# A change to a kernel

A Trainium2 kernel in raw Bass. Each change is traced through the code before it is run; then its result is given, and at the end why.

## The inputs

From the reference program:

~~~python
D_MODEL = 1024
BATCH = 1
SEQ = 256
DEPTH = 1
NORM_EPS = 1e-6
N_BRANCHES = 4
BRANCH_WIDTH = 512
D_FF = 4 * D_MODEL
Q_BLOCK = 128
DN_HEADS = 4
DN_HEAD_DIM = 128
DN_CONV = 4
DN_CHUNK = 64
MLA_HEADS = 4
MLA_Q_RANK = 256
MLA_KV_RANK = 128
MLA_NOPE = 128
MLA_ROPE = 64
MLA_V = 128
MLA_QK_DIM = MLA_NOPE + MLA_ROPE
ROPE_THETA = 10000.0
SG_GROUPS = 4
SG_GROUP_DIM = 128
SG_CHUNK = 128
FOX_HEADS = 4
FOX_HEAD_DIM = 128
IN_SPLITS = (
    3 * DN_HEADS * DN_HEAD_DIM,
    DN_HEADS * DN_HEAD_DIM,
    DN_HEADS,
    DN_HEADS,
    MLA_Q_RANK,
    MLA_KV_RANK,
    MLA_ROPE,
    SG_GROUPS * SG_GROUP_DIM,
    SG_GROUPS * SG_GROUP_DIM,
    3 * FOX_HEADS * FOX_HEAD_DIM,
    FOX_HEADS,
    N_BRANCHES * D_MODEL,
)
D_IN = sum(IN_SPLITS)
DEPTH_2 = 2
PLE_DIM = 256
N_EVEN = (DEPTH_2 + 1) // 2
N_ODD = DEPTH_2 // 2
SSD_HEADS = 16
SSD_HEAD_DIM = 64
SSD_INNER = SSD_HEADS * SSD_HEAD_DIM
SSD_GROUPS = 2
SSD_HPG = SSD_HEADS // SSD_GROUPS
SSD_STATE = 128
def setup_inputs(seed=0):
    out = dict(first_inputs(seed))
    for name, value in second_inputs(seed + 1).items():
        if name != "x":
            out[name + "_2"] = value
    return out
def setup_inputs(seed=0):
    import zlib
    import numpy as np
    out = dict(_drawn_inputs(seed))
    spreads = {}
    factors = {'mla_q_norm_g': 5.233,
     'mla_kv_norm_g': 3.37,
     'mla_qk_q_g': 5.053,
     'mla_qk_k_g': 5.242,
     'fox_q_norm_g': 4.035,
     'fox_k_norm_g': 4.323,
     'ssd_conv_b_2': 8.0,
     'ssd_d_2': 47.886,
     'ssd_norm_w_2': 200.0,
     'b_qkv_2': 8.0,
     'attn_sinks_2': 8.0,
     'b_o_2': 5.099,
     'b_ple_gate_2': 8.0,
     'dn_a_log': 32.6,
     'sg_v_norm_g': 3.476,
     'dn_dt_bias': 8.0,
     'dn_out_norm_g': 3.189}
    for name, (base, spread) in spreads.items():
        noise = np.random.default_rng([zlib.crc32(name.encode()), seed]).standard_normal(out[name].shape)
        drawn = base * np.exp(spread * noise) if base else spread * noise
        out[name] = jnp.asarray(drawn.astype(out[name].dtype))
    for name, factor in factors.items():
        out[name] = (out[name] * factor).astype(out[name].dtype)
    return out
~~~

## The kernel

This version passes the check below. Parts that the changes do not touch are left out, as marked.

~~~python
from contextlib import ExitStack
import numpy as np
import concourse.bass as bass
from concourse import mybir
F32 = mybir.dt.float32
F32R = mybir.dt.float32r
I32 = mybir.dt.int32
ACT = mybir.ActivationFunctionType
ALU = mybir.AluOpType
AX_X = mybir.AxisListType.X
P = 128
TOK = 256
NT = TOK // P
D = 1024
KD = D // P
BANK = 512
NEG = -1.0e30
DN_H = 4
DH = 128
W = 512
MLA_QR, MLA_KVR, NOPE, ROPE = 256, 128, 128, 64
QK = NOPE + ROPE
DFF = 4096
IN_SIZES = (3 * W, W, DN_H, DN_H, MLA_QR, MLA_KVR, ROPE, W, W, 3 * W, DN_H, 4 * D)
(O_DN, O_Z, O_A, O_B, O_CQ, O_CKV, O_KR, O_SU, O_SV, O_FOX, O_FF, O_GATE) = (
    [sum(IN_SIZES[:i]) for i in range(len(IN_SIZES))])
ABC = O_SU - O_A
SSD_H, SSD_D, SSD_N, SSD_G = 16, 64, 128, 2
XBC = SSD_H * SSD_D + 2 * SSD_G * SSD_N
DFF2 = ((8 * D + 3 * 256 - 1) // (3 * 256)) * 256
KF2 = DFF2 // P
PLE = 256
AH, AKV, AD = 16, 4, 64
M_XBC, M_DT, M_B = D, D + XBC, D + XBC + SSD_H
M_C, M_H = M_B + D, M_B + 2 * D
ALPHA = 4 ** 0.25
ZA, ZB = 336, 344
UK = 2
RAW = 5
SPLIT = 6
APART = 4
AHEAD = SPLIT - 1
# ... lines 43 to 49 stand in the diff
def pieces(c0, width):
    if width == ABC + DN_H:
        return (c0, ABC), (O_FF, DN_H)
    if width == SSD_H + ZA:
        return (c0, SSD_H), (0, ZA)
    return ((c0, width),)
def gemm_plan():
    g = []
    for j, n in enumerate(("dq", "dk", "dv")):
        g.append((n, "w_in", KD, O_DN + j * W, W, "F"))
    g.append(("abc", "w_in", KD, O_A, ABC + DN_H, "T"))
    g.append(("z", "w_in", KD, O_Z, W, "T"))
    for j, n in enumerate(("fq", "fk", "fv")):
        g.append((n, "w_in", KD, O_FOX + j * W, W, "T"))
    g.append(("sv", "w_in", KD, O_SV, W, "T"))
    g.append(("su", "w_in", KD, O_SU, W, "F"))
    def gates(i):
        for c in range(2):
            g.append((f"gate{i}_{c}", "w_in", KD, O_GATE + i * D + c * W, W, "T"))
    def branch(i):
        for c in range(2):
            g.append((f"br{i}_{c}", f"w_branch{i}", 4, c * W, W, "T"))
    gates(0)
    branch(0)
    for j in range(2):
        g.append((f"uq{j}", "mla_w_uq", 2, j * 2 * QK, 2 * QK, "T"))
    for j in range(2):
        g.append((f"ukv{j}", "mla_w_ukv", 1, j * W, W, "T"))
    for i in (2, 1, 3):
        gates(i)
        branch(i)
    for c in range(2):
        g.append((f"wo{c}", "w_out", KD, c * W, W, "T"))
    for c in range(DFF // HW):
        g.append((f"f1_{c}", "w_ff1", KD, c * HW, HW, "B"))
    for c in range(2):
        g.append((f"f2_{c}", "w_ff2", DFF // P, c * W, W, "M"))
    for c in range(3):
        if c == 2:
            g.append(("dt", "w_in_mix", KD, M_DT, SSD_H + ZA, "T"))
        g.append((f"xbc{c}", "w_in_mix", KD, M_XBC + c * W, W, "F"))
    for c in range(2):
        g.append((f"mz{c}", "w_in_mix", KD, ZA + c * ZB, ZB, "T"))
    for c in range(2):
        for n, o in (("sc", M_C), ("sh", M_H), ("sb", M_B)):
            g.append((f"{n}{c}", "w_in_mix", KD, o + c * W, W, "F"))
    for part, k0 in (("a", KD), ("b", 0)):
        for c in range(2):
            g.append((f"mo{c}{part}", "w_out_mix", KD, c * W, W, "T", k0))
    for i in range(2):
        if i == 1:
            for part, k0 in (("a", 0), ("", 4)):
                g.append((f"aq0{part}", "w_qkv", 4, 0, W, "F", k0))
                g.append((f"ak{part}", "w_qkv", 4, D, AKV * AD, "F", k0))
            g.append(("av", "w_qkv", KD, D + AKV * AD, AKV * AD, "T"))
            g.append(("aq1", "w_qkv", KD, W, W, "F"))
            for part, k0, kt in (("a", 0, 2), ("b", 2, 2), ("c", 4, 4)):
                for c in range(2):
                    g.append((f"ao{c}{part}", "w_o", kt, c * W, W, "T", k0))
        for c in range(2):
            g.append((f"pw{i}_{c}", f"w_ple{i}", 2, c * W, W, "T"))
        for c in range(DFF2 // HW):
            g.append((f"fg{i}_{c}", f"w_gate{i}", KD, c * HW, HW, "B"))
            g.append((f"fu{i}_{c}", f"w_up{i}", KD, c * HW, HW, "B"))
        for c in range(2):
            g.append((f"fd{i}_{c}", f"w_down{i}", KF2, c * W, W, "M"))
        for c in range(2):
            g.append((f"pg{i}_{c}", f"w_pgate{i}", KD, c * W, W, "T"))
    chunks, units, left = {}, [], [0, 0]
    for n, (name, w, kt, c0, width, mode, *k0) in enumerate(g):
        if mode == "M":
            mixed = MIXED[name[:-2]]
            if c0 == 0:
                units += [(w, UK * p, UK, col, W) for p in range(mixed) for col in (0, W)]
            units += [(w, UK * p, UK, c0, W) for p in range(mixed, kt // UK)]
            left[n % 2] += 1
            chunks[name] = (n, len(units) - kt // UK, len(units), kt, width, "T", left[n % 2])
# ... lines 127 to 130 left out
        if name not in PARTIAL:
            left[n % 2] += 1
        chunks[name] = (n, first, len(units), kt, width, mode, left[n % 2])
# ... lines 134 to 190 left out
def build(nc, a, out):
# ... lines 192 to 198 left out
    with ctx:
# ... lines 200 to 203 left out
        raw = sb("raw", [P, RAW, UK, BANK])
        whi = sb("whi", [P, SPLIT, UK, BANK], F32R)
        wlo = sb("wlo", [P, SPLIT, UK, BANK], F32R)
        X = sb("X", [P, NT, D])
# ... lines 208 to 215 left out
        ss = sb("ss", [P, 16])
        rs = sb("rs", [P, 16])
# ... lines 218 to 264 left out
        merged = sb("merged", [P, NT, D], where=m1)
# ... lines 266 to 307 left out
        f1q = sb("f1q", [P, NT, D], where=m2)
        fShi = sb("fShi", [P, len(SUMS["f2"]), 4, P], F32R, m2)
        fSlo = sb("fSlo", [P, len(SUMS["f2"]), 4, P], F32R, m2)
# ... lines 311 to 321 left out
        xdt = sb("xdt", [P, NT, D], where=m3a)
# ... lines 323 to 326 left out
        lnr = sb("lnr", [P, 5, D])
# ... lines 328 to 332 left out
        zz = sb("zz", [P, NT, D], where=m3)
        yd = sb("yd", [P, NT, D], where=m3)
# ... lines 335 to 337 left out
        xe = sb("xe", [P, D], where=m3)
        hst = sb("hst", [P, D], where=m3)
# ... lines 340 to 351 left out
        hShi = sb("hShi", [P, len(SUMS["fd0"]), 4, P], F32R, m4)
        hSlo = sb("hSlo", [P, len(SUMS["fd0"]), 4, P], F32R, m4)
# ... lines 354 to 362 left out
        bo = sb("bo", [P, D], where=m5)
# ... lines 364 to 386 left out
        names = """p0_in f_rows x_in x1_in id_in r_in c_in k_in w_hi w_lo w_used evac0 evac1 t_pe t_hi t_lo rstd rs_turned g_in g_col cols dn_sqh dn_sql
# ... lines 388 to 393 left out
        S = {n: sem(n) for n in names}
        s_raw = [sem(f"s_raw{i}") for i in range(RAW)]
# ... lines 396 to 398 left out
        arrived, per_slot = [], [0] * RAW
        for u, (w, k, nk, c0, width) in enumerate(units):
            per_slot[u % RAW] += len(pieces(c0, width))
            arrived.append(per_slot[u % RAW])
        def piece(buf, u):
            _, _, nk, _, width = units[u]
            slot = buf[:, u % (RAW if buf is raw else SPLIT)]
            if nk > UK:
                slot = slot.rearrange("p u (h w) -> p (u h) w", w=width)
            return slot[:, 0:nk, 0:width]
        wshi, wslo = (XT[:, i].rearrange("p k t -> p (k t)").rearrange("p (j n) -> p j n", n=BANK) for i in range(2))
        f1sum = f1q[:].rearrange("p t d -> p (t d)").rearrange("p (j n) -> p j n", n=BANK)
        sums_of = {"f2": (f1sum, fShi, fSlo), "fd0": (hsum, hShi, hSlo), "fd1": (hsum, hShi, hSlo)}
        tokens_free = {"f2": f"f1_{DFF // HW - 1}", "fd0": f"fu0_{DFF2 // HW - 1}", "fd1": f"fu1_{DFF2 // HW - 1}"}
        def pair_units(stage, p):
            _, first, end, _, _, _, _ = chunks[f"{stage}_0"]
            at = end - (end - first - MIXED[stage]) - 2 * MIXED[stage] + 2 * p
            return at, at + 1
        own_lows = {stage: range(pair_units(stage, SUMS[stage][0])[0], pair_units(stage, MIXED[stage])[0])
                    for stage in MIXED}
        sum_rights = {pair_units(stage, p)[1]: (stage, s) for stage in MIXED for s, p in enumerate(SUMS[stage])}
        def landed(name):
            return chunks[name][2]
        def begun(name, n):
            return chunks[name][1] + n
        def branch_tiles(i):
            at = 4 * (0, 0, 1, 1)[i]
            return slice(at, at + 4)
        def accT(name):
            n, _, _, _, w, _, _ = chunks[name]
            return acc[:, n % 2, :, 0:w]
        def accF(name):
            n, _, _, _, w, _, _ = chunks[name]
            return acc[:, n % 2].rearrange("p b (f t) -> p (b f) t", t=TOK)[:, 0:w // P, :]
        def accB(name, part):
            n, _, _, _, w, _, _ = chunks[name]
            return acc[:, n % 2, 0:w // P, part * TOK:(part + 1) * TOK]
        f1s = pm[:, 3, :].rearrange("p (f t) -> p f t", t=TOK)
        hm = pm[:, 3, :].rearrange("p (f t) -> p f t", t=TOK)
        def last_gate(j):
            if j == 0:
                return accT("pg1_1")[:, 0]
            return acc[:, (chunks["pg1_1"][0] + j - 1) % 2, 1, (j - 1) * HW:j * HW]
        GATES = (0, 2, 1, 3)
        def row_bank(hb):
            return (0, 1, 3)[hb % 3]
        def scores(st):
            return pm[:, 2 * (st % 2):2 * (st % 2) + 2, 0:3 * P]
        def scores_sinks(st):
            return pm[:, 2 * (st % 2):2 * (st % 2) + 2, 0:3 * P + 2]
        def heads_tiles(br, st):
            at = branch_tiles((1, 3)[st // 2]).start + 2 * (st % 2)
            return br[:, at:at + 2, :].rearrange("p a b -> p (a b)")
        def score_side(st, i):
            at = 3 * P + 8 * i
            return pm[:, 2 * (st % 2), at:at + 4].rearrange("p (h j) -> p h j", h=2)
        FILLED = [begun("aq1", 1), begun("aq1", 2), begun("ao0a", 0), begun("ao1a", 0), begun("ao0b", 0),
                  begun("ao1b", 0), begun("ao0c", 0), begun("ao0c", 1)]
        def diag(j):
            return slice(64 * j, 64 * j + 64)
        def own(first, j):
            return pm[diag(j), first:first + 2, :].rearrange("p a (k s) -> p (a k) s", s=P)[:, :, diag(j)]
        def by_tile(ap):
            return ap.rearrange("p (k s) -> p k s", s=64)
        def level_end(s):
            return begun("fv", s + 2) if s < 3 else begun("sv", s - 2)
        block = ctx.enter_context(nc.Block())
        @block.sync
        def _(sp_):
            sp_.dma_start(X[:, 0, :], a["x"][0:P, :]).then_inc(S["x_in"], 16)
            sp_.dma_start(X[:, 1, :], a["x"][P:2 * P, :]).then_inc(S["x1_in"], 16)
            for u, (w, k, nk, c0, width) in enumerate(units):
                if u == 5:
                    sp_.dma_start(rowsA[KD:n_a, :], a["rows_a"][KD:n_a, :]).then_inc(S["r_in"], 16)
                    sp_.dma_start(rowsB[0:n_b, :], a["rows_b"]).then_inc(S["r_in"], 16)
                    sp_.dma_start(posi[:], a["positions"]).then_inc(S["p0_in"], 16)
                    sp_.dma_start(ct[:, HEAD_COLS:], a["consts"][:, HEAD_COLS:]).then_inc(S["k_in"], 16)
# ... lines 476 to 482 stand in the diff
                    sp_.dma_start(piece(raw, u)[:, :, at:at + n], src).then_inc(s_raw[u % RAW], 16)
                    at += n
            rows_out = out.rearrange("(t p) d -> p t d", p=P)
            sp_.wait_ge(S["x_end"], 3)
            sp_.dma_start(rows_out[:, :, 0:W], X[:, :, 0:W]).then_inc(S["out_done"], 16)
            for j, (t, at, n) in enumerate(((0, W, W), (1, W, HW), (1, W + HW, HW))):
                sp_.wait_ge(S["x_end"], 4 + j)
                sp_.dma_start(rows_out[:, t, at:at + n], X[:, t, at:at + n]).then_inc(S["out_done"], 16)
            sp_.wait_ge(S["out_done"], 64)
        @block.gpsimd
        def _(pool):
            nc.gpsimd.memset(still[:], 1.0).then_inc(S["still"], 1)
            for u, (w, k, nk, c0, width) in enumerate(units):
                if u in (begun("fg1_4", 0), begun("fg1_5", 0)):
                    t = int(u == begun("fg1_5", 0))
                    pool.wait_ge(S["t_pe"], turns["x7"][0] + 4)
                    pool.wait_ge(S["ln_in"], 16 * 5 * 2)
                    nc.gpsimd.tensor_tensor(X[:, t, :], X[:, t, :], lnr[:, 1, :], ALU.add).then_inc(S["x7_b"], 1)
                if any(u in own for own in own_lows.values()):
                    continue
                if u - 1 in [own[-1] for own in own_lows.values()]:
                    pool.wait_ge(S["w_lo"], u)
                pool.wait_ge(S["w_hi"], u + 1)
                nc.gpsimd.tensor_tensor(piece(wlo, u), piece(raw, u), piece(whi, u).bitcast(F32),
                                        ALU.subtract).then_inc(S["w_lo"], 1)
        @block.scalar
        def _(act):
            seq = [0]
            def link(ins):
                seq[0] += 1
                ins.then_inc(S["act_seq"], 1)
                act.wait_ge(S["act_seq"], seq[0])
            def fn(out_, in_, func, **k):
                return nc.scalar.activation(out_, in_, func, **k)
            def logs():
                nc.scalar.preload_act_table_set("natural_log_exp_and_others")
            split = [0]
            def high_halves(until):
                while split[0] < min(until, len(units)):
                    u = split[0]
                    w, k, nk, c0, width = units[u]
                    act.wait_ge(s_raw[u % RAW], 16 * arrived[u])
                    if u >= SPLIT:
                        act.wait_ge(S["w_used"], u - SPLIT + 1)
                    if u in sum_rights:
                        fn(piece(whi, u)[:, 1, :], piece(raw, u)[:, 1, :], ACT.Copy).then_inc(S["w_hi"], 1)
                    else:
                        fn(piece(whi, u), piece(raw, u), ACT.Copy).then_inc(S["w_hi"], 1)
                    split[0] += 1
                    if u - 1 in sum_rights:
                        sum_highs(*sum_rights[u - 1])
            def sum_highs(stage, s):
                g, wsum = SUM_FIRST[stage] + s, sums_of[stage][0]
                if s == 0:
                    act.wait_ge(S["w_used"], landed(tokens_free[stage]))
                for part in range(2):
                    if s:
                        act.wait_ge(S["u_used"], 2 * g - 1 + part)
                    act.wait_ge(S["u_sum"], 2 * g + part + 1)
                    fn(wshi[:, 2 * part:2 * part + 2, :], wsum[:, 2 * part:2 * part + 2, :], ACT.Copy)\
                        .then_inc(S["u_hi"], 1)
            def ready(name):
                high_halves(landed(name) + AHEAD)
                act.wait_ge(S["w_used"], landed(name))
            def leave(name, out_, func=ACT.Copy):
                ready(name)
                view = accF(name) if chunks[name][5] == "F" else accT(name)
                fn(out_, view, func).then_inc(evac_at(name)[0], 1)
            def turn(name, hi, gain=None, first=0, stop=None):
                g0, n, nf = turns[name]
                for g in range(first, n if stop is None else stop):
                    k = min(2, nf - 2 * g)
                    act.wait_ge(S["t_pe"], g0 + g + 1)
                    bank = pm[:, (g0 + g) % 4, 0:k * TOK].rearrange("p (f t) -> p f t", t=TOK)
                    if gain is None:
# ... lines 558 to 562 left out
            def turn_half(name, hi, t, h, bias=None):
# ... lines 564 to 566 left out
                if bias is None:
# ... lines 568 to 575 left out
            def rstd(out_, in_, n, eps, k=1):
# ... lines 577 to 582 left out
            fn(XN1[:, 0, :], X[:, 0, :], ACT.Square, accum_out=ss[:, 0:1])
# ... lines 584 to 591 left out
            link(fn(XN1[:, 1, :], X[:, 1, :], ACT.Square, accum_out=ss[:, 1:2]))
            act.wait_ge(S["id_in"], 16)
            rstd(rs[:, 0:NT], ss[:, 0:NT], D, eps6).then_inc(S["rstd"], 1)
# ... lines 595 to 648 left out
            fn(merged[:], fx[:, :, 0:D], ACT.Square).then_inc(S["f_sq"], 1)
# ... lines 650 to 685 left out
            rstd(rs[:, 0:8], ss[:, 0:8], DH, eps6).then_inc(S["dn_orn"], 1)
# ... lines 687 to 718 left out
            for i in range(2):
                act.wait_ge(S["m_ss"], i + 1)
                rstd(rs[:, 8 * i:8 * i + 8], ss[:, 8 * i:8 * i + 8], QK, eps6).then_inc(S["m_rn"], 1)
# ... lines 722 to 788 left out
            for t in range(NT):
                last = fn(f1q[:, t, :], X[:, t, :], ACT.Square, accum_out=ss[:, t:t + 1])
            link(last)
            rstd(rs[:, 0:NT], ss[:, 0:NT], D, eps6).then_inc(S["rstd"], 1)
# ... lines 793 to 838 left out
            leave("mz1", zz[:, :, ZA + ZB:D], ACT.Silu)
            logs()
            def squares(b):
                act.wait_ge(S["b_yd"], b + 1)
                t, cols = b // 2, slice((b % 2) * W, (b % 2 + 1) * W)
                return fn((xe, hst)[t][:, cols], yd[:, t, cols], ACT.Square, accum_out=ss[:, b:b + 1])
# ... lines 845 to 855 left out
            rstd(rs[:, 0:4], ss[:, 0:4], W, eps5).then_inc(S["y_ss"], 1)
# ... lines 857 to 871 left out
            def layer_norm(n, t):
                act.wait_ge(S["ln_sum"], 2 * n + t + 1)
                rstd(rs[:, t:t + 1], moments[:, t, 1:2], 1, eps5).then_inc(S["ln_rs"], 1)
# ... lines 875 to 989 left out
        def _(v):
            seq = [0]
            V = nc.vector
            def link(ins):
                seq[0] += 1
                ins.then_inc(S["dve_seq"], 1)
                v.wait_ge(S["dve_seq"], seq[0])
            def turn(name, hi, lo, gain=None, first=0, stop=None):
                g0, n, nf = turns[name]
                for g in range(first, n if stop is None else stop):
# ... lines 1000 to 1002 left out
                    if gain is None:
# ... lines 1004 to 1011 left out
            def turn_half(name, hi, lo, t, h, bias=None):
# ... lines 1013 to 1015 left out
                if bias is None:
# ... lines 1017 to 1035 left out
            def half_variance(first, n, sums, count, eps, sign=1.0):
                return V.tensor_scalar(rv[:, first:first + n], sums, -0.5 * sign / count, -0.5 * sign * eps, ALU.mult, ALU.add)
            def refine_columns(first, n, sign=1.0):
                cols = [slice(c, c + 1) for c in range(first, first + n)]
                for c in cols:
                    last = V.tensor_scalar(rw[:, c], rv[:, c], rs[:, c], rs[:, c], ALU.mult, ALU.mult)
                link(last)
                for c in cols:
                    last = V.tensor_scalar(rs[:, c], rw[:, c], 1.5 * sign, rs[:, c], ALU.add, ALU.mult)
                link(last)
# ... lines 1046 to 1070 left out
            v.wait_ge(S["rstd"], 1)
            sums, z = acc[:, 1, 1, 0:NT], acc[:, 1, 1, NT:2 * NT]
            link(V.tensor_scalar(sums, ss[:, 0:NT], -0.5 / D, -0.5e-6, ALU.mult, ALU.add))
            for t in range(NT):
                last = V.tensor_scalar(z[:, t:t + 1], sums[:, t:t + 1], rs[:, t:t + 1], rs[:, t:t + 1], ALU.mult, ALU.mult)
            link(last)
            for t in range(NT):
                last = V.tensor_scalar(rs[:, t:t + 1], z[:, t:t + 1], 1.5, rs[:, t:t + 1], ALU.add, ALU.mult)
# ... lines 1079 to 1251 left out
            for n in range(4):
# ... lines 1253 to 1265 left out
                if n == 0:
                    V.tensor_copy(d_s, pm[:, 3, :]).then_inc(S["sc_s"], 1)
                    v.wait_ge(S["f_rn"], 1)
                    V.tensor_tensor(fx[:, :, 0:D].rearrange("p t (k d) -> p t k d", d=DH),
                                    fx[:, :, 0:D].rearrange("p t (k d) -> p t k d", d=DH),
# ... lines 1271 to 1289 left out
            V.tensor_reduce(ss[:, 0:8], d_osq.rearrange("p (k s) -> p k s", s=P), AX_X, ALU.add)\
                .then_inc(S["dn_oss"], 1)
            v.wait_ge(S["dn_oss"], 1)
            link(variance(scratch(3, 8), ss[:, 0:8], DH, 1e-6))
            v.wait_ge(S["dn_orn"], 1)
            link(refine(rs[:, 0:8], rs[:, 0:8], scratch(3, 8), scratch(3, 8, 16)))
            o_acc = pm[:, 1:3, :].rearrange("p a (h s) -> p (a h) s", s=P)
            link(V.tensor_tensor(o_acc, o_acc, rs[:, 0:8].unsqueeze(2).to_broadcast([P, 8, P]), ALU.mult))
# ... lines 1298 to 1342 left out
            for i in range(2):
                v.wait_ge(S["m_sqs"], i + 1)
                V.tensor_reduce(ss[:, 8 * i:8 * i + 8], msq[:].rearrange("p (k d) -> p k d", d=QK), AX_X, ALU.add)\
# ... lines 1346 to 1350 left out
                r8 = rs[:, 8 * i:8 * i + 8]
                link(variance(scratch(3, 8), ss[:, 8 * i:8 * i + 8], QK, 1e-6))
# ... lines 1353 to 1367 left out
                V.tensor_tensor(rt[:, 1], x2, sin, ALU.mult)
                V.tensor_tensor(ro[:, 1], x2, cos, ALU.mult)
                link(V.tensor_tensor(rt[:, 3], x1, sin, ALU.mult))
                V.tensor_tensor(mqR[:, i, :, :, 0:32], ro[:, 0], rt[:, 1], ALU.subtract)
                V.tensor_tensor(mqR[:, i, :, :, 32:ROPE], ro[:, 1], rt[:, 3], ALU.add)
                V.tensor_tensor(q8[:, :, 0:NOPE], n8[:, :, 0:NOPE], g8[:, :, 0:NOPE], ALU.mult)\
                    .then_inc(S["m_rope"], 1)
            causal = span("causal0", "causal1").unsqueeze(1).to_broadcast([P, 2, 3 * P])
            def masked1(st):
                sc, neg = scores(st), attn_neg2[:, st % 2, 0:2]
                scale, add = (QK ** -0.5, causal) if st < 2 else (DH ** -0.5, fD[:, 2 * st - 4:2 * st - 2])
                v.wait_ge(S["a_sc"], st + 1)
                link(V.scalar_tensor_tensor(out=sc, in0=sc, scalar=scale, in1=add, op0=ALU.mult, op1=ALU.add))
                V.tensor_reduce(neg[:, :, 0:1], sc[:, :, 0:P], AX_X, ALU.max, negate=True)
                V.tensor_reduce(neg[:, :, 1:2], sc[:, :, P:3 * P], AX_X, ALU.max, negate=True).then_inc(S["a_s"], 1)
            def weighted1(st):
                sc, total, inv = scores(st), attn_sum2[:, st % 2, 0:2], attn_inv2[:, st % 2, 0:2]
                v.wait_ge(S["a_e"], st + 1)
                link(V.reciprocal(inv, total))
                V.tensor_tensor(pS[:, st % 2, :, 0:P], sc[:, :, 0:P], inv[:, :, 0:1].to_broadcast([P, 2, P]), ALU.mult)
                V.tensor_tensor(pS[:, st % 2, :, P:3 * P], sc[:, :, P:3 * P],
                                inv[:, :, 1:2].to_broadcast([P, 2, 2 * P]), ALU.mult).then_inc(S["a_p"], 1)
            def output_low1(st):
                v.wait_ge(S["a_hi"], st + 1)
                V.tensor_tensor(heads_tiles(BRlo, st), pm[:, 2 * (st % 2), :], heads_tiles(BRhi, st).bitcast(F32),
                                ALU.subtract).then_inc(S["a_lo"], 1)
            merge(2, 0)
            masked1(0)
            masked1(1)
            weighted1(0)
            weighted1(1)
            output_low1(0)
            output_low1(1)
            masked1(2)
            merge(2, 1)
            masked1(3)
            weighted1(2)
            weighted1(3)
            output_low1(2)
            output_low1(3)
            merge(1, 0)
            merge(1, 1)
            merge(3, 0)
            turn("merged", XThi, XTlo, stop=2)
            merge(3, 1)
            turn("merged", XThi, XTlo, first=2)
            def added(name, c):
                v.wait_ge(S["w_used"], landed(name))
                x = X[:, :, c * W:(c + 1) * W]
                V.tensor_tensor(x, accT(name), x, ALU.add).then_inc(evac_at(name)[0], 1)
            added("wo0", 0)
            turn("x2", XThi, XTlo, lambda f: acol("norm2_g", f), stop=2)
            added("wo1", 1)
            turn("x2", XThi, XTlo, lambda f: acol("norm2_g", f), first=2)
            def token_sums(stage, c, bank):
                s = SUMS[stage].index(c)
                _, hi, lo = sums_of[stage]
                t4 = bank.rearrange("p f t -> p (f t)").rearrange("p (j t) -> p j t", t=P)
                s4 = pm[:, s % 2, :].rearrange("p (j t) -> p j t", t=P)
                spare = f1r if stage == "f2" else sg
                a11, a21, s2 = spare[:, 0, 0:P], spare[:, 0, P:2 * P], spare[:, 1, 0:P]
                link(V.tensor_copy(spare[:, 0, :], bank[:, 0, :]))
                link(V.tensor_tensor(s4[:, 0:2, :], t4[:, 0:4:3, :], a21.unsqueeze(1).to_broadcast([P, 2, P]),
                                     ALU.subtract))
                for o in (s2, s4[:, 2, :]):
                    last = V.scalar_tensor_tensor(out=o, in0=s4[:, 1, :], scalar=-1.0, in1=a11,
                                                  op0=ALU.mult, op1=ALU.subtract)
                link(last)
                link(V.tensor_tensor(s4[:, 3, :], t4[:, 2, :], s2, ALU.add))
                return hi[:, s], lo[:, s], s4
            def split_sums(hi, lo, s4):
                link(V.tensor_copy(hi, s4))
                V.tensor_tensor(lo, s4, hi.bitcast(F32), ALU.subtract).then_inc(S["x_sum"], 1)
            def low_half(u, rows=slice(0, UK)):
# ... lines 1442 to 1448 stand in the diff
                    left, right = pair_units(stage, p)
# ... lines 1450 to 1457 stand in the diff
                    b11, b21, b12, b22 = (piece(raw, u)[:, i, :] for u in (left, right) for i in range(UK))
                    V.tensor_tensor(wsum[:, 0, :], b11, b12, ALU.add)
                    link(V.tensor_tensor(wsum[:, 1, :], b12, b22, ALU.add))
# ... lines 1461 to 1467 stand in the diff
                        at = slice(2 * part, 2 * part + 2)
# ... lines 1469 to 1493 stand in the diff
                return V.scalar_tensor_tensor(out=x, in0=pm[:, bank, :], scalar=r, in1=x, op0=ALU.mult,
                                              op1=ALU.add)
            def fold(into):
                for t, c in ((0, 0), (1, 0), (0, 1), (1, 1)):
                    last = into(t, c, 0)
                link(last)
                for t, c in ((1, 0), (0, 1), (1, 1)):
                    last = into(t, c, 1)
                link(last)
                into(1, 0, 2)
                into(0, 1, 3)
                link(into(1, 1, 2))
                return into(1, 1, 3)
            fold(folded)
            def scaled(name, c):
                v.wait_ge(S["w_used"], landed(name))
                for t in range(NT):
                    x = X[:, t, c * W:(c + 1) * W]
                    last = V.scalar_tensor_tensor(out=x, in0=accT(name)[:, t], scalar=rs[:, 8 + t:9 + t], in1=x,
                                                  op0=ALU.mult, op1=ALU.add)
                last.then_inc(evac_at(name)[0], 1)
            scaled("f2_0", 0)
            turn("x3", XThi, XTlo, stop=2)
            scaled("f2_1", 1)
            turn("x3", XThi, XTlo, first=2)
            def per_head(col):
                return col.unsqueeze(col.ndim).to_broadcast(list(col.shape) + [SSD_D])
            def by_head(ap):
                return ap.rearrange("p (h d) -> p h d", d=SSD_D)
            for j in range(3):
                v.wait_ge(S["w_used"], landed(f"xbc{j}"))
                for back in range(4):
                    for f in range(4 * j, 4 * j + 4):
                        w, x = bcol("ssd_conv_w", 12 * (3 - back) + f), accF(f"xbc{j}")[:, f % 4, 0:TOK - back]
                        if back == 0:
                            last = V.tensor_scalar(xbcT[:, f, :], x, w, bcol("ssd_conv_b", f), ALU.mult, ALU.add)
                        else:
                            last = V.scalar_tensor_tensor(out=xbcT[:, f, back:], in0=x, scalar=w,
                                                          in1=xbcT[:, f, back:], op0=ALU.mult, op1=ALU.add)
                    if back < 3:
                        link(last)
                last.then_inc(evac_at(f"xbc{j}")[0], 1)
                if j == 1:
                    turn("p0", PThi, PTlo)
                    v.wait_ge(S["w_used"], landed("dt"))
                    gd = accT("dt")[:, :, 0:SSD_H]
                    link(V.tensor_tensor(gd, gd, headv("ssd_dt_bias").unsqueeze(1).to_broadcast([P, NT, SSD_H]),
                                         ALU.add))
                    link(V.tensor_copy(logit[:], gd))
                    V.scalar_tensor_tensor(out=sp_y[:], in0=gd, scalar=-1.0, in1=logit[:], op0=ALU.mult,
                                           op1=ALU.max).then_inc(S["dt_in"], 1)
                    v.wait_ge(S["s_xs"], 1)
                    for t in range(NT):
                        V.tensor_tensor(by_head(yd[:, t, :]),
                                        by_head(pm[:, 2 * t:2 * t + 2, :].rearrange("p a b -> p (a b)")),
                                        per_head(headv("ssd_d")), ALU.mult)
                    v.wait_ge(S["dt_e"], 1)
                    softplus = softplus_tail(logit[:], sp_y[:], SSD_H,
                                             acc[:, chunks["dt"][0] % 2, 0, SSD_H + ZA:BANK], 0, 32)
                    V.tensor_copy(dtv[:], softplus)
                    V.scalar_tensor_tensor(out=da[:], in0=softplus, scalar=-1.0,
                                           in1=ea2[:].unsqueeze(1).to_broadcast([P, NT, SSD_H]),
                                           op0=ALU.mult, op1=ALU.mult).then_inc(S["dt_done"], 1)
            v.wait_ge(S["dt_done"], 1)
            for t in range(NT):
                x = by_head(pm[:, 2 * t:2 * t + 2, :].rearrange("p a b -> p (a b)"))
                V.tensor_tensor(by_head(xdt[:, t, :]), x, per_head(dtv[:, t, :]), ALU.mult).then_inc(S["s_xd"], 1)
            v.wait_ge(S["s_cb"], 1)
            V.tensor_tensor(cbm[:], pm[:, 2, :].rearrange("p (k s) -> p k s", s=P),
                            con("tri").unsqueeze(1).to_broadcast([P, 4, P]), ALU.mult)
            v.wait_ge(S["s_ac"], 1)
            sums = pm[:, 3, 2 * P:2 * P + 3 * SSD_H].rearrange("p (k h) -> p k h", k=3)
            link(V.tensor_copy(acs[:, 0:2, :], sums[:, 0:2, :]))
            V.tensor_tensor(acs[:, 2, :], sums[:, 2, :], acs[:, 0, :], ALU.subtract).then_inc(S["s_acc"], 1)
# ... lines 1568 to 1640 left out
            link(half_variance(0, 4, ss[:, 0:4], W, 1e-5))
            refine_columns(0, 4)
            y4 = yd[:].rearrange("p t (g d) -> p (t g) d", g=2)
            for k in range(4):
                last = V.tensor_scalar(y4[:, k, :], y4[:, k, :], rs[:, k:k + 1], None, ALU.mult)
# ... lines 1646 to 1664 left out
            def scaled(at, turned, t, c):
                cols = slice(c * W, (c + 1) * W)
                V.scalar_tensor_tensor(out=X[:, t, cols], in0=staged(turned, t, c), scalar=rs[:, t:t + 1],
                                       in1=lnr[:, at + 1, cols], op0=ALU.mult, op1=ALU.add).then_inc(S["xh"], 1)
            def first_half(n, at, turned, t):
                v.wait_ge(S["ln_sum"], 2 * n + t + 1)
                link(half_variance(t, 1, moments[:, t, 1:2], 1, 1e-5))
# ... lines 1672 to 1674 left out
                refine_columns(t, 1)
# ... lines 1676 to 1715 left out
            def feed_forward(i):
                for c in range(DFF2 // HW):
# ... lines 1718 to 1734 left out
                    made = token_sums(f"fd{i}", c, hm) if c in SUMS[f"fd{i}"] else None
                    V.tensor_tensor(Hlo[:, 2 * c:2 * c + 2, :], hm, Hhi[:, 2 * c:2 * c + 2, :].bitcast(F32),
                                    ALU.subtract).then_inc(S["h_lo"], 1)
                    if made:
                        split_sums(*made)
                mixed_lows(f"fd{i}")
# ... lines 1741 to 1827 left out
            def layer_norm_by_tile():
                def moments_of(t):
                    summed(2, "x7", t)
                    v.wait_ge(S["ln_sum"], 2 * 2 + t + 1)
                    link(half_variance(t, 1, moments[:, t, 1:2], 1, 1e-5, -1.0))
                def root(t):
                    v.wait_ge(S["ln_rs"], 2 * 2 + t + 1)
                    refine_columns(t, 1, -1.0)
                def unbiased(t, c):
                    cols = slice(c * W, (c + 1) * W)
                    v.wait_ge(S["x7_c"], 2 * t + c + 1)
                    V.scalar_tensor_tensor(out=X[:, t, cols], in0=staged("x7", t, c), scalar=rs[:, t:t + 1],
# ... lines 1840 to 1872 left out
        def _(pe):
            T = nc.tensor
            def turn(name, src, first=0, stop=None):
                g0, n, nf = turns[name]
                for g in range(first, n if stop is None else stop):
# ... lines 1878 to 1897 left out
            def enter(name):
                n, _, _, _, _, _, left = chunks[name]
                before = left - 1 if name not in PARTIAL else left
# ... lines 1901 to 1913 left out
            def tiles_apart(name, hi, lo, half, between={}, apart=APART, ready=None):
                n, first, end, kt, width, mode, left = chunks[name]
                if end - first == apart:
                    enter(name)
                for t in range(NT):
                    for u in range(end - apart, end):
                        if (t, u - end + apart) in between:
                            between[t, u - end + apart]()
                        if ready is not None:
                            pe.wait_ge(*ready(t, u - first))
                        if t == 0:
                            pe.wait_ge(S["w_lo"], u + 1)
# ... lines 1926 to 1930 left out
            def units_B(name, us, ready):
                n, first, _, kt, width, _, _ = chunks[name]
                for u in us:
                    pe.wait_ge(S["w_hi"], u + 1)
                    for i in range(units[u][2]):
                        k = 2 * UK * (u - first) + i
                        if ready is not None and i % UK == 0:
# ... lines 1938 to 1941 left out
                for u in us:
                    pe.wait_ge(S["w_lo"], u + 1)
# ... lines 1944 to 1951 left out
            def product(name, hi, lo, start=0, stop=None, ready=None, used=1):
                n, first, end, kt, width, mode, left = chunks[name]
# ... lines 1954 to 1956 left out
                us = range(first + start, end if stop is None else first + stop)
# ... lines 1958 to 1962 left out
                for u in us:
                    pe.wait_ge(S["w_lo"], u + 1)
                    for i in range(units[u][2]):
                        k = STEP[mode] * (u - first) + i
                        if ready is not None and i % UK == 0:
# ... lines 1968 to 2031 left out
            def low_part(j):
                pe.wait_ge(S["w_lo"], first_dq + j + 1)
# ... lines 2034 to 2040 left out
            for t in range(NT):
                last = row_of(acc[:, 1, 0, t * P:(t + 1) * P], rs[:, t:t + 1])
# ... lines 2043 to 2108 left out
            def half(name, hi, lo, u, i, used=1):
# ... lines 2110 to 2112 left out
                if i == 0:
                    pe.wait_ge(S["w_lo"], first + u + 1)
# ... lines 2115 to 2370 left out
            def side(stage, c, t):
                return acc[:, chunks[f"{stage}_{c}"][0] % 2, t, :]
            def plain_pair(stage, p, hi, lo, ready):
                for c, u in enumerate(pair_units(stage, p)):
                    if p == 0:
                        enter(f"{stage}_{c}")
                    pe.wait_ge(*ready(p))
                    pe.wait_ge(S["w_lo"], u + 1)
                    for i in range(UK):
                        k, at = UK * p + i, u % SPLIT
                        for t in range(NT):
                            last = three(side(stage, c, t), hi[:, k, toks[t]], lo[:, k, toks[t]],
                                         whi[:, at, i, :], wlo[:, at, i, :], start=k == 0)
                    last.then_inc(S["w_used"], 1)
            def sums_pair(stage, p, hi, lo, ready):
                s, (left, right) = SUMS[stage].index(p), pair_units(stage, p)
                g, la, ra = SUM_FIRST[stage] + s, left % SPLIT, right % SPLIT
                opens, ends = s == 0, s == len(SUMS[stage]) - 1
                _, shi, slo = sums_of[stage]
# ... lines 2390 to 2393 left out
                pe.wait_ge(*ready(chunks[f"{stage}_0"][3] // UK - 1 if opens else p))
                pe.wait_ge(S["w_lo"], left + 1)
                three(pm[:, 0, :], *token_side(0, 0), whi[:, la, 0, :], wlo[:, la, 0, :], opens, ends)
                three(side(stage, 0, 0), *token_side(1, 0), whi[:, la, 1, :], wlo[:, la, 1, :])\
                    .then_inc(S["w_used"], 1)
                pe.wait_ge(S["x_sum"], g + 1)
                pe.wait_ge(S["w_lo"], right + 1)
                three(side(stage, 1, 0), *sum_side(3), whi[:, ra, 1, :], wlo[:, ra, 1, :]).then_inc(S["w_used"], 1)
# ... lines 2402 to 2406 left out
                three(side(stage, 0, 1), *token_side(1, 1), wshi[:, 3, :], wslo[:, 3, :]).then_inc(S["u_used"], 1)
            def mixed_pairs(stage, hi, lo, ready):
                for p in range(MIXED[stage]):
                    (sums_pair if p in SUMS[stage] else plain_pair)(stage, p, hi, lo, ready)
                product(f"{stage}_0", hi, lo, MIXED[stage])
            mixed_pairs("f2", FFhi, FFlo, lambda p: (S["f1_lo"], p + 1))
            units_f2 = DFF // P // UK
            product("f2_1", FFhi, FFlo, MIXED["f2"], units_f2 - 1)
# ... lines 2415 to 2428 left out
            for t in range(NT):
                for f in range(8):
                    last = T.transpose(flat(t * D + f * P), xbcT[:, f, t * P:(t + 1) * P], ident)
# ... lines 2432 to 2506 left out
            def feed_forward(i):
# ... lines 2508 to 2522 left out
                def second_tile():
# ... lines 2524 to 2526 left out
                    pe.wait_ge(S["w_lo"], begun(ahead, 1))
# ... lines 2528 to 2582 left out
            def between(st):
                if st == 0:
                    query(2)
                elif st == 1:
                    query(4)
                elif st == 2:
                    query(6)
                    query(7)
                elif st == 3:
                    out_tile("ao1a", 0, 0)
                elif st == 4:
                    out_tile("ao0b", 2, 0)
                elif st == 5:
                    out_tile("ao1b", 2, 0)
                else:
                    half("ao0c", AThi[:, 4:8], ATlo[:, 4:8], 0, st - 6)
# ... lines 2599 to 2624 left out
            for st in range(8):
# ... lines 2626 to 2630 left out
                between(st)
# ... lines 2632 to 2644 left out
            pe.wait_ge(S["w_lo"], begun("ao0c", 2))
            last_rows(0, 0, 0)
            pe.wait_ge(S["w_lo"], begun("ao1c", 2))
# ... lines 2648 to 2656 left out
            pe.wait_ge(S["w_lo"], begun("pw1_0", 1))
# ... lines 2658 to 2662 left out
            pe.wait_ge(S["w_lo"], begun("pw1_1", 1))
# ... lines 2664 to 2681 left out
            for u in range(first + 1, end):
                pe.wait_ge(S["w_lo"], u + 1)
# ... lines 2684 to 2699 left out
def kernel(**inputs):
# ... lines 2701 to 2704 left out
    arrays = {"x": flat("x", TOK, D), "consts": CONST_ARRAY, "w_in": flat("w_in", D, -1)}
# ... lines 2706 to 2735 left out
    out = nc.dram_tensor("out_x", (TOK, D), F32, kind="ExternalOutput").ap()
    build(nc, a, out)
    r = run_bass_kernel_spmd(nc, [{f"in_{n}": v for n, v in arrays.items()}], core_ids=[0])
    return r.results[0]["out_x"].reshape(1, TOK, D)
~~~

## The check

Each version is built for the chip and then run in the instruction-level simulator with its race detector on. The run must end, and the outputs must be finite and agree with the reference within bounds. A version can fail by a data race, a semaphore race, a deadlock, NaN or inf, wrong values, a read of memory that it has not written, or a refusal by the build. The simulator fills memory that was never written with NaN and refuses most reads of bytes that still belong to an earlier tile.

## Change 1, to the kernel above

~~~diff
--- before.py
+++ after.py
@@ -43,7 +43,7 @@
 HW = W // 2
 STEP = {"T": UK, "F": UK, "B": 2 * UK}
 MIXED = {"f2": 13, "fd0": 6, "fd1": 6}
-SUMS = {"f2": (2, 3, 5, 6, 8, 9, 11, 12), "fd0": (2, 3, 5), "fd1": (2, 3, 5)}
+SUMS = {"f2": (2, 4, 5, 7, 9, 10, 12), "fd0": (2, 3, 5), "fd1": (2, 3, 5)}
 SUM_FIRST = {"f2": 0, "fd0": len(SUMS["f2"]), "fd1": len(SUMS["f2"]) + len(SUMS["fd0"])}
 PARTIAL = ("aq0a", "aka", "mo0a", "mo1a", "ao0a", "ao1a", "ao0b", "ao1b")
 CONTINUED = ("aq0", "ak", "mo0b", "mo1b", "ao0b", "ao1b", "ao0c", "ao1c")
@@ -476,7 +476,7 @@
                     sp_.dma_start(heads[:], a["heads"].partition_broadcast(P)).then_inc(S["c_in"], 16)
                     sp_.dma_start(o_g[:], a["dn_out_norm_g"].partition_broadcast(P)).then_inc(S["c_in"], 16)
                 if u >= RAW:
-                    sp_.wait_ge(S["w_lo"], u - RAW + 1)
+                    sp_.wait_ge(S["w_lo"], u - RAW + (2 if u - RAW + 1 in sum_rights else 1))
                 at = 0
                 for col, n in pieces(c0, width):
                     src = a[w][k * P:(k + nk) * P, col:col + n].rearrange("(k p) n -> p k n", p=P)
@@ -1442,7 +1442,7 @@
                 v.wait_ge(S["w_hi"], u + 1)
                 V.tensor_tensor(piece(wlo, u)[:, rows, :], piece(raw, u)[:, rows, :],
                                 piece(whi, u)[:, rows, :].bitcast(F32), ALU.subtract).then_inc(S["w_lo"], 1)
-            def mixed_lows(stage):
+            def mixed_lows(stage, between=None):
                 wsum = sums_of[stage][0]
                 v.wait_ge(S["w_lo"], own_lows[stage][0])
                 for p in range(SUMS[stage][0], MIXED[stage]):
@@ -1450,8 +1450,11 @@
                     if p not in SUMS[stage]:
                         low_half(left)
                         low_half(right)
+                        if between is not None and p == SUMS[stage][0] + 1:
+                            between()
                         continue
                     g = SUM_FIRST[stage] + SUMS[stage].index(p)
+                    low_half(left)
                     v.wait_ge(S["w_hi"], right + 1)
                     if g:
                         v.wait_ge(S["u_lo"], 2 * g)
@@ -1461,7 +1464,6 @@
                     V.engine_nop().then_inc(S["u_sum"], 1)
                     link(V.tensor_tensor(wsum[:, 2, :], wsum[:, 0, :], b22, ALU.add))
                     V.tensor_tensor(wsum[:, 3, :], wsum[:, 2, :], b21, ALU.add).then_inc(S["u_sum"], 1)
-                    low_half(left)
                     low_half(right, slice(1, UK))
                     for part in range(2):
                         v.wait_ge(S["u_hi"], 2 * g + part + 1)
@@ -1469,25 +1471,28 @@
                         V.tensor_tensor(wslo[:, at, :], wsum[:, at, :], wshi[:, at, :].bitcast(F32), ALU.subtract)\
                             .then_inc(S["u_lo"], 1)
                 v.wait_ge(S["u_used"], 2 * (SUM_FIRST[stage] + len(SUMS[stage])))
+            made = None
             for c in range(DFF // HW):
                 v.wait_ge(S["w_used"], landed(f"f1_{c}"))
                 if c >= 1:
                     v.wait_ge(S["f1_hi"], c)
-                if c == 7:
-                    v.wait_ge(S["rstd"], 2)
-                    link(half_variance(0, NT, ss[:, 0:NT], D, 1e-6))
-                    refine_columns(0, NT)
-                    link(V.tensor_tensor(rs[:, 8:8 + NT], rs[:, 0:NT], rs[:, 0:NT], ALU.mult))
-                    link(V.tensor_scalar(rs[:, 8 + NT:8 + 2 * NT], rs[:, 8:8 + NT], -1.0, None, ALU.mult))
                 link(V.tensor_copy(f1r[:], accB(f"f1_{c}", 1)))
                 V.tensor_tensor(f1r[:], accB(f"f1_{c}", 0), f1r[:], ALU.add).then_inc(evac_at(f"f1_{c}")[0], 1)
+                if made:
+                    split_sums(*made)
                 v.wait_ge(S["f1_hi"], c + 1)
                 made = token_sums("f2", c, f1s) if c in SUMS["f2"] else None
                 V.tensor_tensor(FFlo[:, 2 * c:2 * c + 2, :], f1s, FFhi[:, 2 * c:2 * c + 2, :].bitcast(F32),
                                 ALU.subtract).then_inc(S["f1_lo"], 1)
-                if made:
-                    split_sums(*made)
-            mixed_lows("f2")
+            if made:
+                split_sums(*made)
+            def squared_roots():
+                v.wait_ge(S["rstd"], 2)
+                link(half_variance(0, NT, ss[:, 0:NT], D, 1e-6))
+                refine_columns(0, NT)
+                link(V.tensor_tensor(rs[:, 8:8 + NT], rs[:, 0:NT], rs[:, 0:NT], ALU.mult))
+                link(V.tensor_scalar(rs[:, 8 + NT:8 + 2 * NT], rs[:, 8:8 + NT], -1.0, None, ALU.mult))
+            mixed_lows("f2", squared_roots)
             def folded(t, c, bank):
                 x = X[:, t, c * W:(c + 1) * W]
                 r = rs[:, 8 + NT * c + t:9 + NT * c + t]
~~~

### Trace

1. The hunks in diff order.
 - `SUMS["f2"]` goes from 8 pairs to 7, `(2, 4, 5, 7, 9, 10, 12)`. `fShi`, `fSlo`, `SUM_FIRST`, `sum_rights`, `own_lows` and the counts of `x_sum`, `u_sum`, `u_hi`, `u_lo` and `u_used` follow.
 - The sync queue's `w_lo` wait rises by one where the slot's old unit is the left of a summed pair (`raw`).
 - `mixed_lows` gains `between`, called after plain pair `SUMS[stage][0] + 1`.
 - `low_half(left)` moves ahead of the weight sums (`wlo`, `raw`, `w_lo`).
 - In the f1 loop the `rstd` block leaves c == 7 and becomes `squared_roots` (`rs`, `rv`, `rw`, `ss`). `split_sums` is deferred to the next trip (`pm` banks 0 and 1, `fShi`, `fSlo`, `x_sum`).

2. Counts after the new `SUMS`. `SUM_FIRST` is 0, 7, 10. For f2 the loop produces seven `split_sums`, so `x_sum` reaches 7, and fd0 starts at g = 7 and waits for 8. Each g gives two increments of `u_sum`, `u_hi` and `u_lo`; the closing wait `2 * (SUM_FIRST[stage] + len(SUMS[stage]))` is 14 for f2, 20 for fd0 and 26 for fd1. At fd0's first sum the Vector engine waits `u_lo` 14, which f2 supplied. `own_lows` depends on `SUMS[stage][0]` = 2 and `MIXED` = 13, both unchanged, so the gpsimd queue skips the same units. `fShi[:, s]` has s from 0 to 6 in a tile of 7. The counts agree.

3. Does the early `low_half(left)` let a DMA overwrite `raw` while the sums still read it? Now `w_lo` reaches left + 1 before `b11` and `b21` are read by `wsum[:, 0, :]` and `wsum[:, 3, :]`. The slot of left is refilled by u = left + 5. There u − RAW + 1 = left + 1 = right, which is a key of `sum_rights` because `pair_units` returns `at, at + 1`. The wait is therefore w_lo ≥ left + 2, raised by `low_half(right, ...)`, issued after the last read of `b21`. The Trainium skill's VectorE page says a next op does not start until the pipe empties unless it is not held, and its PSUM page calls the VectorE queue strict FIFO; the read of `b21` comes before the increment on that queue, and the writing of `wlo` cannot finish ahead of it. The next unit, u = right + 5, waits for right + 1, the same number. The slot is protected.

4. Does the stricter wait close a cycle? Loading left + 5 needs `low_half(right)`, which needs `w_hi` right + 1 and so raw unit right, already loaded as left + 1. It also needs `u_lo` 2g from the previous sum. That sum needs `u_hi`, given by `sum_highs` after the high half of the previous right + 1. With adjacent pairs 4 and 5 that unit is the left of pair 5; its load waits on `w_lo` for units at least four back. Its high half waits `w_used` ≥ (right + 1) − 5, a unit of pair 3, which the tensor queue finishes without pair 4's sums. `sum_highs` waits `u_used` of the previous sum, from pair 2. Nothing points forward. At the last sum, p = 12, right + 1 is the first f2_0 unit after the mixed range, and its high half needs its load and a `w_used`, both released by pair 11 or earlier. No cycle.

5. Is `wlo` free when `low_half(left)` runs early? It waits `w_hi` left + 1, and the scalar engine gave that only after `w_used` ≥ left − 5, which frees slot left % 6. The tensor queue may now start the products of left earlier: they read `whi[:, la]`, `wlo[:, la]` and tokens, not `wshi`. The sum products follow `pe.wait_ge(S["w_lo"], right + 1)` and lines left out; `u_lo` comes after both low halves in old and new order alike. The `whi` slot of left may be refilled after `w_used`, and its only other reader is `low_half(left)`, already complete by `w_lo`.

6. Deferred `split_sums`. Trip 0: `made` is None. Trip 2: s = 0, `s4` in bank 0, linked. Trip 3: after the `f1r` add, `hi` is copied with a link, `lo` subtracted, `x_sum` = 1; then `made` becomes None. Trips 4 and 5: s = 1 in bank 1, split in trip 5 before `token_sums` fills bank 0 with s = 2; that is split in trip 6. Does the rewritten `f1r`, used as `spare`, damage a pending split? The tuple holds only `hi, lo, s4`, and `s4` is in `pm`. Trip 12: s = 6, bank 0, split in trip 13. After trip 15 `made` is None, since 15 is not in `SUMS`.

7. Can the tensor queue write `pm[:, 0, :]` while a split still reads bank 0? The first sum pair does so before its `x_sum` wait. It is preceded by `ready(chunks[...][3] // UK - 1 if opens else p)`, that is `f1_lo` ≥ 16 (kt = 32). `f1_lo` 14 already follows the split of trip 13 on the Vector queue, so banks 0, 1 and 3 are quiet. During the f1 loop the printed scalar and tensor work uses bank 3 and `acc`, so a deferred read of banks 0 and 1 meets nothing new there.

8. What went with the removed c == 7 block? Its `v.wait_ge(S["rstd"], 2)` also stood before the first write of `wsum`, and for f2 `wsum` is `f1q`, which the scalar engine writes in `fn(f1q[:, t, :], X[:, t, :], ACT.Square, accum_out=...)`. Now `between()` runs at p = 3, after p = 2 has written `wsum[:, 0, :]`. Is that a race on `f1q`? The `Square` loop stands at the top level of the scalar program. The old code waited for it at c == 7 before evacuating `f1_7`, and `f1_hi` 8 needs that evacuation, so the `Square` and its `link(last)` precede `f1_hi` 8 in scalar program order; otherwise the passing version would hang. The new code waits `f1_hi` ≥ 16 in trip 15 before `mixed_lows`. `link(last)` holds the scalar queue until the second `Square` completes, and the queue is strict FIFO, so `f1_hi` 16 orders both writes. The scalar lines of the f1 loop are left out, but this argument needs only their position. The race closes.

9. `squared_roots` itself. `p == SUMS[stage][0] + 1` is p = 3 for f2, not in `SUMS`, so the branch is reached once. fd0 and fd1 pass no `between`. In `squared_roots` each dependent step is linked; `rs[:, 8:12]` is complete before `fold(folded)` and `scaled`, its printed readers. `ss[:, 0:NT]` is next written by `squares`, well after f2. `rstd` 2 was already reached on the path of step 8, so the later wait cannot hold. Operands are the same SBUF columns as before.

10. Does the moved order inside `mixed_lows` leave a same-engine hazard? `wsum[:, 2, :]` is linked before `wsum[:, 3, :]`; `low_half(right)` reads `raw` and `whi`, not `wsum`; `wslo` waits `u_hi`, whose producer waited `u_sum` for `wsum[:, 3, :]`. The first `u_sum` rides on `engine_nop` after a link. `wslo` reuse is covered by `u_hi`, given after `u_used`. Fewer summed pairs send more pairs through `plain_pair`, for the same product; `opens` and `ends` are s = 0 and s = 6, at p = 2 and 12.

11. No fault is found. The riskiest accesses are the reads of `raw` left after its `w_lo` has risen, closed by `(2 if u - RAW + 1 in sum_rights else 1)`, and the `wsum` write over `f1q`, closed by `v.wait_ge(S["f1_hi"], c + 1)` in trip 15. The remaining risk is in lines left out around `sums_pair`. The forecast is a pass.

Verdict before the run: it passes the check (chance of passing: 88 in 100).

### Result

The version passed the check. It also gave the right result on a Trainium2 chip.

## Why change 1 passed

A near version failed with a data race:

~~~text
RaceCondition: Single-core race (core 0)
WRITE(raw) without proper synchronization with prior op READ(raw) which is DVE instruction #413, but this WRITE is only synchronized with DVE instructions through #412. The current op is SDMA packets on HWDGE queue of SP (qSPDynamicHW) engines 0,1,2,3,4,5,6,7,8,9,10,11,12,13,14,15 (#153 on engine 0).
Prior Instruction I-4376 : DVE TensorTensor wait:S[w_hi]>=138 out=[dt.float32@f1q_set:[[2048, 128], [1, 512]]] in=[dt.float32@raw_set+1024:[[5120, 128], [1, 512]], dt.float32@raw_set+2048:[[5120, 128], [1, 512]]] op=AluOpType.add 
[cut]
~~~

From that version to this one:

~~~diff
--- before.py
+++ after.py
@@ -477,5 +477,5 @@
                     sp_.dma_start(o_g[:], a["dn_out_norm_g"].partition_broadcast(P)).then_inc(S["c_in"], 16)
                 if u >= RAW:
-                    sp_.wait_ge(S["w_lo"], u - RAW + 1)
+                    sp_.wait_ge(S["w_lo"], u - RAW + (2 if u - RAW + 1 in sum_rights else 1))
                 at = 0
                 for col, n in pieces(c0, width):
~~~

The place most easily broken is the reuse of `raw`. Change 1 issues `low_half(left)` before the weight sums, so `w_lo` reaches left + 1 while `b11` and `b21` are still to be read from left's slot. The unit that refills it is left + 5. Its `u - RAW + 1` equals right, a key of `sum_rights`, so the new sync line waits for left + 2. Only `low_half(right, slice(1, UK))` gives that count, and it is issued on the Vector queue after the last read, `wsum[:, 3, :]`.

The near version keeps the old `u - RAW + 1`. Its message names the pair: an SP DMA writes `raw`, ordered after Vector instruction #412 only, and #413 reads `raw`. That read waits `w_hi` 138, so right is 137 and left 136; the offsets 1024 and 2048 are slots 1 and 2, 136 % 5 and 137 % 5. It is the sum `b11 + b12`. The refill, likely unit 141, waited for only 137, which `low_half(left)` gives just before the sum. In the kernel before the change, `low_half(left)` came after the sums, so 137 covered their reads.

The deciding rule comes from the code, confirmed by the message: a slot's release count must come after its last reader.

The trace in hindsight. The forecast was right, and step 3 decided it: left + 5 now waits for left + 2. The near run's race is the one that step asked about. Step 4 is false where it says the high half's `w_used` wait is "a unit of pair 3". With L the left of pair 5, L − 5 counts units through L − 6, the left of pair 2; no cycle follows from that either. Step 8 rested on left-out scalar lines for the order of the `Square` writes and `f1_hi`, and step 7 on left-out work around banks 0 and 1. The pass, with no race reported, settles both for the simulator.

To carry over. When a low half that also releases a buffer slot is moved ahead of other reads of that slot, recount the refill's wait so that it reaches an increment on a compute instruction that the reading engine issues after the last of those reads.
